# A change to a kernel

A Trainium2 kernel in raw Bass. Each change is traced through the code before it is run; then its result is given, and at the end why.

## The inputs

From the reference program:

~~~python
D_MODEL = 1024
BATCH = 1
SEQ = 256
DEPTH = 2
N_MIXERS = 2
RET_QK_DIM = 256
RET_HEADS = D_MODEL // RET_QK_DIM
RET_V_DIM = 2 * RET_QK_DIM
RET_QK = RET_HEADS * RET_QK_DIM
RET_V = RET_HEADS * RET_V_DIM
RET_CHUNK = 128
ROPE_BASE = 10000.0
DILATED_PAIRS = ((128, 1), (512, 4), (2048, 16))
ATT_GROUPS = 3
ATT_HEAD_DIM = 64
ATT_HEADS = D_MODEL // ATT_HEAD_DIM
ATT_GROUP_W = ATT_HEADS * ATT_HEAD_DIM
BAND_BLOCK = 128
NUM_BUCKETS = 32
MAX_DISTANCE = 2048
D_FF = ((8 * D_MODEL + 3 * 256 - 1) // (3 * 256)) * 256
DEEPNORM_ALPHA = (2 * DEPTH) ** 0.25
DEEPNORM_BETA = (8 * DEPTH) ** -0.25
LN_EPS = 1e-5
GN_EPS = 1e-5
D_MIX = D_MODEL
ATT_HEADS_2 = 8
ATT_HD = 64
D_ATT = ATT_HEADS_2 * ATT_HD
D_CONV = 256
CONV_GROUPS = 4
CONV_K = 31
D_RNN = 256
RNN_BLOCKS = 4
RNN_BD = D_RNN // RNN_BLOCKS
RNN_CONV_K = 4
RG_C = 8.0
Q_BLOCK = 128
EPS = 1e-6
Q0, Q1 = 0, D_ATT
K0, K1 = Q1, Q1 + D_ATT
V0, V1 = K1, K1 + D_ATT
F0, F1 = V1, V1 + ATT_HEADS_2
R0, R1 = C1, C1 + D_RNN
def setup_inputs(seed=0):
    out = dict(first_inputs(seed))
    for name, value in second_inputs(seed + 1).items():
        if name != "x":
            out[name + "_2"] = value
    return out
def setup_inputs(seed=0):
    import zlib
    import numpy as np
    out = dict(_drawn_inputs(seed))
    spreads = {}
    factors = {'rel_bias': 2.99,
     'norm1_g_2': 4.299,
     'conv_dw_b_2': 11.632,
     'conv_ln_g_2': 42.876,
     'conv_ln_b_2': 44.051,
     'rg_conv_b_2': 2.8,
     'rg_b_r_2': 24.07,
     'rg_b_i_2': 8.0,
     'norm2_g_2': 29.693,
     'final_g_2': 35.296}
    for name, (base, spread) in spreads.items():
        noise = np.random.default_rng([zlib.crc32(name.encode()), seed]).standard_normal(out[name].shape)
        drawn = base * np.exp(spread * noise) if base else spread * noise
        out[name] = __import__('jax').numpy.asarray(drawn.astype(out[name].dtype))
    for name, factor in factors.items():
        out[name] = (out[name] * factor).astype(out[name].dtype)
    return out
~~~

## The kernel

This version passes the check below. Parts that the changes do not touch are left out, as marked.

~~~python
from contextlib import ExitStack
import numpy as np
import concourse.bass as bass
from concourse import mybir
F32 = mybir.dt.float32
F32R = mybir.dt.float32r
U32 = mybir.dt.uint32
ACT = mybir.ActivationFunctionType
ALU = mybir.AluOpType
AX = mybir.AxisListType.X
P = 128
T = 256
D = 1024
DB = D // P
TILE = 1024
NC_T = T // P
# ... lines 17 to 54 left out
NCONST = 656
# ... lines 56 to 61 left out
NVEC = 276
def build(nc, stream, x_in, consts, ret_c, att_c, vecs, rg_w, keys, scratch, out):
    with ExitStack() as ctx:
        def sb(name, cols, dt=F32):
            return ctx.enter_context(nc.sbuf_tensor(name, [P, *cols], dt))
        def sem(name):
            return ctx.enter_context(nc.semaphore(name))
        arena = sb("arena", [32768])
        xr = sb("xr", [NC_T, D])
        xs = sb("xs", [DB, 2, T], F32R)
        xh, xl = xs[:, :, 0, :], xs[:, :, 1, :]
        with nc.sbuf_tensor("raw", [P, 4, TILE], F32) as raw:
            pass
        low = sb("wl", [4, DB, P], F32R)
        wl = [low[:, i, :, :] for i in range(4)]
        wh = [sb(f"wh{i}", [DB, P], F32R) for i in range(4)]
        mh, ml = sb("mh", [4, T], F32R), sb("ml", [4, T], F32R)
        cst = sb("cst", [NCONST])
        vec = sb("vec", [NVEC])
# ... lines 81 to 87 left out
        ps = ctx.enter_context(nc.psum_tensor("ps", [P, 8, 512], F32))
        ps_a, ps_t, ps_x = ps[:, 0:4, :], ps[:, 4:6, :], ps[:, 6:8, :]
        acc = ps_a.rearrange("p a (b t) -> p (a b) t", b=2)
# ... lines 91 to 100 left out
        ident, ones = cst[:, C_ID:C_ID + P], cst[:, C_ONE:C_ONE + P]
        flip, tri = cst[:, C_J:C_J + P], cst[:, C_MASK:C_MASK + P]
        iota, iota16 = cst[:, C_IOTA:C_IOTA + P], cst[:, C_I16:C_I16 + 16]
        zc, squares = ar(0, NC_T, D), ar(2048, D)
        ln_rows = ar(3072, 2, D)
        by_rstd, nst = ar(5120, NC_T, P), ar(5376, NC_T, 8)
        vec_rows = ar(6144, P)
        acc_rows = ps_a.rearrange("p (c h) n -> p c h n", c=NC_T)
        xr_halves = xr[:, :, :].rearrange("p c (h n) -> p c h n", h=2)
        zT = [ps[:, bank, at:at + T] for bank, at in
# ... lines 111 to 113 left out
        qk, vt, sg = ar(12288, 16, T), ar(16384, NC_T, RH * RV), ar(20480, RVB, T)
# ... lines 115 to 118 left out
        aq, ak, av = ar(8192, 24, T), ar(14336, 24, T), ar(20480, NC_T, G3 * D)
# ... lines 120 to 125 left out
        scores_at = [[ps[:, 3 * n:3 * n + 3, :].rearrange("p a b -> p (a b)")[:, 768 * s:768 * (s + 1)].rearrange(
# ... lines 127 to 131 left out
        ao = ar(0, DB, T)
        ast = ar(2048, 2, 8)
        q2, k2, v2 = ar(8192, 4, T), ar(9216, 4, T), ar(10240, NC_T, 512)
# ... lines 135 to 143 left out
        p2, o2 = ar(22144, 2, 384), ar(23296, DB, T)
# ... lines 145 to 147 left out
        sc = ar(28672, NC_T * H2, 2, P)
# ... lines 149 to 158 left out
        ee, ge = pick_part(0, 2, NC_T * H2, 16), pick_part(512, NC_T * H2, 16)
# ... lines 160 to 163 left out
        gd = pick_part(2176, 2, NC_T * H2)
        e1T, e2T, gT = (pickT[:, m, :] for m in range(3))
        oh = [t.rearrange("p a (b n) -> p (a b) n", b=2) for t in (mh, ml)]
        gated = [pick_part(512 * n, 4, P) for n in range(3)]
        raw_hid = [pick_part(1536 + T * n, T) for n in range(2)]
        hid = ar(0, NK, T)
        o_rows = ar(8192, NC_T, D)
# ... lines 171 to 177 stand in the diff
        n_acc0, n_half, n_row, n_mu, n_zc, n_std, n_by, n_turned, n_hi, n_lo, n_up = (
            sem(f"norm_{s}") for s in "first_chunk second_chunk_half residual mean centred std diagonal turned "
            "hi lo updated".split())
        rows_in_vec, rows_copied, rows_stored, ln_in = (
            sem(f"norm_rows_{s}") for s in "turned copied stored loaded".split())
        rope_mm, rope_done = sem("rope_mm"), sem("rope_done")
        r_s, r_sd, r_y, r_yg, r_sq, r_var, r_std, r_out = (
            sem(f"ret_{s}") for s in "scores decayed y gated squares var std out".split())
        f_mid = sem("ffn_mid")
        silu_done, q_scaled = sem("silu_of_sums_done"), sem("att_queries_scaled")
        b_vec, b_vecc, b_store = sem("bias_vec"), sem("bias_vec_copied"), sem("bias_stored")
        b_in = [sem(f"bias_in{n}") for n in range(4)]
        a_shared, a_s1 = sem("att_scores_bank_shared"), sem("att_scores1")
        a_s, a_b, a_m1, a_m, a_e, a_p, a_t, a_tc, a_o, a_oc, a_hi, a_lo = (
            sem(f"att_{s}") for s in "scores biased max1 max exp probs turned turned_copied out out_copied hi lo".split())
        z_done, cum_done = sem("forget_z"), sem("forget_cum")
        z_abs, z_ln = sem("forget_abs"), sem("forget_ln")
        cv_y, cv_mean, cv_cen, cv_sq, cv_var, cv_std, cv_n, cv_o = (
            sem(f"conv_{s}") for s in "y mean centred squares var std normed out".split())
        k_in = [sem(f"keys_in{j}") for j in range(4)]
        bd_in, xc_done, rg_mm, rg_sig, rates_in, rg_exp, rg_m2, rg_mult, rg_o = (
            sem(s) for s in "bd_in rnn_x rnn_mm rnn_sigmoid rnn_rates rnn_exp rnn_m2 rnn_mult rnn_out".split())
        sp_abs, sp_exp = sem("rate_abs"), sem("rate_exp")
        mask_in, rows_in = sem("mask_rounded"), sem("head_rows_in")
        cv_hi, cv_lo, rg_hi, rg_lo = sem("conv_hi"), sem("conv_lo"), sem("rnn_hi"), sem("rnn_lo")
        p_s, p_sc, pick_step, p_exp, p_e, p_t, p_tc = (
            sem(s) for s in "peer_scores peer_scores_copied peer_pick_step peer_exp "
            "peer_picked peer_turned peer_turned_copied".split())
        g_hot, g_gated = sem("peer_onehots"), sem("peer_gated_rows")
        g_mm, g_mul = sem("peer_gates"), sem("peer_weighted")
        g_put, g_late = sem("peer_gates_put"), sem("peer_late_weighted")
        o_ready, o_stored = sem("out_ready"), sem("out_stored")
        block = ctx.enter_context(nc.Block())
        NORMS = [("ln", "acc", V_LNG, V_LNB), ("ln", "acc", V_LNG + 8, V_LNB + 8),
                 ("ln", "acc", V_LNG + 16, V_LNB + 16), ("ln", "acc", V_LNG + 24, V_LNB + 24),
                 ("rms", None, V_N1, None), ("rms", "acc", V_N2, None),
                 ("rms", "acc", V_N1 + 8, None), ("rms", "acc", V_N2 + 8, None),
                 ("rms", "acc", V_FIN, None)]
        split_before = [8 * sum(j not in (3, 8) for j in range(k)) for k in range(10)]
        ln_before = [sum(m == "ln" for m, *_ in NORMS[:k]) for k in range(10)]
        acc_before = [sum(src == "acc" for _, src, _, _ in NORMS[:k]) for k in range(10)]
        row_before = [3 * sum(src is not None for _, src, _, _ in NORMS[:k]) for k in range(10)]
        def acc_tiles(k):
# ... lines 221 to 226 stand in the diff
                sp.dma_start(raw[:, slot, :], stream[bass.ds(g, 1), :, :].rearrange("a p n -> p (a n)")) \
                    .then_inc(raw_ready[slot], 16)
            def rows_behind(b):
                n = b - START["att"]
# ... lines 231 to 236 left out
                if h == 0 and g == 0:
                    sp.wait_ge(b_store, 16)
                    sp.wait_ge(n_up, 4)
                if h >= 4:
                    sp.wait_ge(a_b, h - 3)
                sp.dma_start(bs[h % 4][:, g, :], bass.AP(
                    scratch.tensor, (g * AH + h) * 384, [[1, P], [1, T]])).then_inc(b_in[h % 4], 16)
            def one_by_one(first, sources):
                for b, g in enumerate(sources, first):
                    sp.wait_ge(mm_done, b - 3)
                    load(b % 4, g)
                    rows_behind(b)
            def in_order(first, end):
                a, z = (first + 3) // 4, end // 4
                one_by_one(first, range(first, 4 * a))
                with sp.Fori(a, z) as i:
                    for s in range(4):
                        sp.wait_ge(mm_done, i * 4 + (s - 3))
                        load(s, i * 4 + s)
                one_by_one(4 * z, range(4 * z, end))
            def in_parts(first, parts):
# ... lines 258 to 265 stand in the diff
                    rows_behind(b)
            def value_parts(g, count):
                return [(g + j // 4 * 4, j % 4) for j in range(count)]
            def out_parts(g, order):
                return [(g + 4 * h, part) for part in order for h in range(2)]
# ... lines 271 to 277 left out
            for p in range(1, DB):
# ... lines 279 to 286 left out
                in_parts(g + 21, out_parts(g + 21, B_PARTS))
                in_order(g + 29, end)
            for n, (c, a, z) in enumerate(OUT_PIECES):
                sp.wait_ge(o_ready, n + 1)
                sp.dma_start(out[c * P:(c + 1) * P, a:z], o_rows[:, c, a:z]).then_inc(o_stored, 16)
# ... lines 292 to 298 stand in the diff
            def gains(k, first=None):
                for n in range(8):
                    if first is not None:
                        pool.wait_ge(mm_done, first + 3 * n)
                    pool.dma_start(ln_rows[:, n // 4, n % 4 * T:(n % 4 + 1) * T],
# ... lines 304 to 310 left out
            pool.dma_start(ac[0:33, :], att_c).then_inc(attc_in, 16)
# ... lines 312 to 334 left out
        def _(act):
# ... lines 336 to 341 left out
            def hi(b, i=None, body=0):
                if i is None and b >= TILES:
                    return
                n = 0 if i is None else i
                act.wait_ge(raw_ready[b % 4], 16 * (b // 4 + 1) + n * (4 * body))
                if b >= 4:
                    act.wait_ge(mm_done, (b - 3) + n * body)
                A(wh[b % 4][:, :, :], raw[:, b % 4, :].rearrange("p (a b) -> p a b", a=DB), ACT.Copy) \
                    .then_inc(w_hi, 1)
            def evacuate(g, e, dst, func=ACT.Copy, i=None, body=0, ebody=0, scale=1.0, bias=None,
# ... lines 352 to 355 left out
                if back:
                    src = src.rearrange("p (c t) -> p c t", c=NC_T)[:, :, ::-1]
                    dst = dst.rearrange("p (c t) -> p c t", c=NC_T)
                kw = {} if bias is None else {"bias": bias}
                A(dst, src, func, scale=scale, **kw).then_inc(evac, 1)
            def run(g0, e0, count, dst, **kw):
                func = kw.get("func", ACT.Copy)
                with act.Fori(0, count // 4) as i:
                    if func != ACT.Copy:
                        A(unused, ones[:, 0:1], func)
                    for j in range(4):
                        hi(g0 + j + 2, i, 4)
# ... lines 368 to 371 left out
            def values(g0, n0, count, dst):
                for m in range(count):
                    hi(g0 + m + 2)
                    if m % 4 == 3:
                        n = m // 4
                        act.wait_ge(mm_done, g0 + m + 1)
                        A(dst[:, 0, 512 * n:512 * (n + 1)], ps_a[:, 2 * ((n0 + n) % 2), :], ACT.Copy) \
                            .then_inc(v_rows[0], 1)
            def one(ap, n):
                return ap[:, bass.ds(n, 1), :].rearrange("p a b -> p (a b)")
            def pair_hi(src, u, i=None, step=0, tile=0, body=0):
# ... lines 383 to 386 left out
                A(mh[:, s:s + 2, :], src, ACT.Copy).then_inc(m_hi, 1)
            def norm(k, nxt=None, before=0, after=0):
                kind, source, gain, bias = NORMS[k]
                eps = vec[:, V_EPS1:V_EPS1 + 1] if kind == "ln" else vec[:, V_EPS2:V_EPS2 + 1]
                for n in range(before):
                    hi(nxt + n)
                A(unused, ones[:, 0:1], ACT.Sqrt)
                for c in range(NC_T):
                    if kind == "ln":
                        act.wait_ge(n_mu, 2 * ln_before[k] + c + 1)
                        link(A(squares, xr[:, c, :], ACT.Square, accum_out=nst[:, c, 2:3], bias=nst[:, c, 1:2]))
                    elif source is None:
                        act.wait_ge(n_up, 2 * ln_before[k - 1] + c + 1)
                        link(A(squares, xr[:, c, :], ACT.Square, accum_out=nst[:, c, 2:3]))
                    elif c == 0:
                        act.wait_ge(n_row, row_before[k] + 1)
                        link(A(squares, xr[:, c, :], ACT.Square, accum_out=nst[:, c, 2:3]))
# ... lines 404 to 411 left out
                    if c == 0 and k == 4:
                        hi(nxt + 1)
                for n in range(before, before + after):
                    hi(nxt + n)
                if k in (3, 8):
                    return
                for b in range(DB):
                    act.wait_ge(n_turned, split_before[k] + b + 1)
                    if kind == "ln":
# ... lines 421 to 438 stand in the diff
                    act.wait_ge(mm_done, m + 1)
                    link(A(v, ps_a[:, 2 * (h % 2), :], ACT.Copy, accum_out=nst[:, 0, 0:1]))
                    link(A(nst[:, 0, 1:2], nst[:, 0, 0:1], ACT.Copy, scale=-1.0 / RV))
                    A(v, v, ACT.Identity, bias=nst[:, 0, 1:2]).then_inc(v_rows[0], 1)
                    act.wait_ge(v_rows[0], h + 1)
            with act.Fori(0, 4) as i:
                for j in range(4):
                    hi(RET_QK + j + 2, i, 4)
            def ret_square(h):
# ... lines 448 to 450 left out
                A(rsq, acc[:, 4 * (h % 2):4 * (h % 2) + 4, :], ACT.Square).then_inc(r_sq, 1)
            def ret_std(h):
                act.wait_ge(r_var, h + 1)
                A(rstat[:, h % 2, 0, :], ps_x[:, 1, 0:T], ACT.Sqrt, bias=vec[:, V_EPS1:V_EPS1 + 1],
                  scale=1.0 / RV).then_inc(r_std, 1)
            for n in range(16):
                hi(RET_G + n + 2)
# ... lines 458 to 466 left out
            for j in range(12):
                hi(RET_O + j + 2)
# ... lines 469 to 472 left out
            for j in range(12, 14):
                hi(RET_O + j + 2)
            norm(0, START["ffn0"], 1, 1)
            def ffn(k):
                name = f"ffn{k}"
                g0, e0, u0 = START[name], EV[name], PAIR[name]
                def a_tiles(g, e, u, i=None):
                    for j in range(4):
                        hi(g + j + 2, i, 12)
# ... lines 482 to 487 left out
                for j in range(2):
                    hi(g0 + j + 2)
                for j in range(2):
                    silu_of_sum(e0 + j, j, fg[:, 0, j * T:(j + 1) * T])
                for j in range(2, 4):
                    hi(g0 + j + 2)
                pair(0, g0)
                with act.Fori(0, (FU - 1) // 2) as i:
                    A(unused, ones[:, 0:1], ACT.Silu)
                    for v in range(2):
                        b = g0 + 4 + 6 * v
                        a_tiles(b, e0 + 4 + 4 * v, v + 1, i)
                        hi(b + 4 + 2, i, 12)
                        pair(v + 1, b, i)
                        hi(b + 5 + 2, i, 12)
# ... lines 503 to 505 left out
            def att_tile(p, i):
                g, m = g0 + (24 + 6 * p if p else 0) + i, 8 * (i // 2) + p
                for b in range(g + 2, g + 3) if p or i > 1 else range(g + 2, g + 4 - 2 * i):
                    hi(b)
                if i % 2 == 0:
                    act.wait_ge(evac, e0 + 6 * p + i + 1)
                    A(aq[:, m, :].rearrange("p (c t) -> p c t", c=NC_T),
                      sums[:, i // 2 % 2, :].rearrange("p (c t) -> p c t", c=NC_T)[:, :, ::-1],
                      ACT.Copy, scale=HD ** -0.5).then_inc(q_scaled, 1)
            for i in range(6):
                att_tile(0, i)
                if i == 3:
                    act.wait_ge(b_vec, 1)
                    for g in range(G3):
                        A(bv[0:AH, g, :], ps_a[0:AH, g, 0:384], ACT.Copy).then_inc(b_vecc, 1)
            values(g0 + 6, 4, 24, av)
# ... lines 522 to 530 left out
            def turned(h):
                dst = turned_at[h % 2]
                act.wait_ge(a_t, h + 1)
                A(dst[:, 0:512], ps[:, turn_bank(h), :], ACT.Copy).then_inc(a_tc, 1)
                A(dst[:, 512:1024], ps[:, 6, :], ACT.Copy).then_inc(a_tc, 1)
                A(dst[:, 1024:1152], ps[:, 7, 0:P], ACT.Copy).then_inc(a_tc, 1)
            def outs(p):
                act.wait_ge(a_o, 2 * p + 2)
                A(ao[:, p, :].rearrange("p (c t) -> p c t", c=NC_T),
                  ps[:, 7, T:2 * T].rearrange("p (c t) -> p c t", c=NC_T)[:, :, ::-1], ACT.Copy).then_inc(a_oc, 2)
            def outs_hi(p):
                act.wait_ge(a_oc, 2 * p + 2)
                A((mh if p < 4 else xh)[:, p, :], ao[:, p, :], ACT.Copy).then_inc(a_hi, 1)
            for p in range(1, DB):
# ... lines 545 to 564 left out
            hi(g0 + 74)
            turned(13)
            hi(g0 + 75)
# ... lines 568 to 573 left out
            hi(g0 + 76)
            hi(g0 + 77)
            turned(14)
            hi(g0 + 78)
            turned(15)
            hi(g0 + 79)
# ... lines 580 to 585 left out
            for k in range(2):
                g0, e0 = START[f"b{k}"], EV[f"b{k}"]
                dsts = [(fz[0:H2, 0, :], ACT.Identity, {"bias": vec[0:H2, V_BF + k:V_BF + k + 1], "rows": H2})]
# ... lines 589 to 605 left out
                def turned2(h):
                    act.wait_ge(a_t, n0 + h + 1)
                    A(p2T[h % 2], ps_x[:, 0, 0:384], ACT.Copy).then_inc(a_tc, 1)
                def out2(j):
                    act.wait_ge(a_o, n0 + 2 * j + 2)
                    A(o2[:, j, :], ps_x[:, 1, 0:T], ACT.Copy).then_inc(a_oc, 2)
                def heads_hi(j):
                    act.wait_ge(a_oc, n0 + 2 * j + 2)
                    A((mh[:, 1 + j, :] if j < 3 else xh[:, 3, :]), o2[:, j, :], ACT.Copy).then_inc(a_hi, 1)
                for p in range(27):
# ... lines 616 to 620 left out
                    if p == 1:
                        A(ident_r, ident, ACT.Copy).then_inc(mask_in, 1)
                        A(tri_r, tri, ACT.Copy).then_inc(mask_in, 1)
# ... lines 624 to 626 left out
                    elif p == 5:
                        act.wait_ge(rg_mm, k + 1)
                        for b in range(2):
                            c = 2 * k + b
                            A(rr[:, b, :], ps_a[:, 0, b * T:(b + 1) * T], ACT.Sigmoid,
                              bias=vec[:, V_BR + c:V_BR + c + 1]).then_inc(rg_sig, 1)
                            A(ri[:, b, :], ps_a[:, 1, b * T:(b + 1) * T], ACT.Sigmoid,
                              bias=vec[:, V_BI + c:V_BI + c + 1]).then_inc(rg_sig, 1)
# ... lines 635 to 641 left out
                    elif p == 10:
                        act.wait_ge(mm_done, g0 + 11)
                        A(v2[:, 0, :], ps_a[:, 2, :], ACT.Copy).then_inc(v_rows[0], 1)
                    elif 13 <= p < 23 and p % 2:
# ... lines 646 to 653 left out
                        else:
                            act.wait_ge(rg_o, k + 1)
                            A(xh[:, 6:8, :], o2[:, 6:8, :], ACT.Copy).then_inc(rg_hi, 1)
# ... lines 657 to 669 left out
                    elif p == 25:
                        act.wait_ge(cv_n, k + 1)
                        for b in range(2):
                            c = 2 * k + b
                            A(o2[:, 4 + b, :], cy[:, b, :], ACT.Silu, scale=vec[:, V_CG + c:V_CG + c + 1],
                              bias=vec[:, V_CN + c:V_CN + c + 1]).then_inc(cv_o, 1)
                        act.wait_ge(cv_o, 2 * k + 2)
                        A(xh[:, 4:6, :], o2[:, 4:6, :], ACT.Copy).then_inc(cv_hi, 1)
# ... lines 678 to 704 left out
                for c in range(NC_T):
                    A(pickT[:, 0:3, c * P:(c + 1) * P], ps_x[:, c, 0:384].rearrange("p (a b) -> p a b", a=3),
                      ACT.Copy).then_inc(p_tc, 1)
# ... lines 708 to 730 left out
                def put_gates(n):
                    first = U_FREE + n + 1
                    act.wait_ge(g_mm, U_STEPS * k + n + 1)
                    A(hid[:, first:NK, 4 * n:4 * n + 4],
                      ps_a[:, n % 4, :].rearrange("p (t m) -> p m t", t=4)[:, first:NK, :], ACT.Copy).then_inc(g_put, 1)
# ... lines 736 to 738 left out
                for n in range(U_LATE):
                    hi(gu + U_FREE + n + 2)
# ... lines 741 to 750 left out
                with act.Fori(0, 31) as i:
                    for j in range(4):
                        hi(gv + j + 2, i, 4)
# ... lines 754 to 756 left out
                for j in range(124, 126):
                    hi(gv + j + 2)
# ... lines 759 to 763 left out
        def _(dve):
# ... lines 765 to 771 left out
            def lo(b, i=None, body=0):
                if i is None and b >= TILES:
                    return
                n = 0 if i is None else i
                dve.wait_ge(w_hi, b + 1 + n * body)
                V.tensor_tensor(wl[b % 4][:, :, :], raw[:, b % 4, :].rearrange("p (a b) -> p a b", a=DB),
                                wh[b % 4][:, :, :].bitcast(F32), ALU.subtract).then_inc(w_lo, 1)
# ... lines 779 to 781 left out
            def pair_lo(src, u, i=None, step=0):
# ... lines 783 to 785 left out
                V.tensor_tensor(ml[:, s:s + 2, :], src, mh[:, s:s + 2, :].bitcast(F32), ALU.subtract) \
                    .then_inc(m_lo, 1)
            def residual(k, c, halves):
                ln, h = NORMS[k][0] == "ln", slice(halves[0], halves[-1] + 1)
# ... lines 790 to 794 left out
            def norm(k, nxt=None, before=0, after=0, first_sum=None):
# ... lines 796 to 813 left out
                def centred(c):
# ... lines 815 to 817 left out
                    V.scalar_tensor_tensor(out=zc[:, c, :], in0=xr[:, c, :], scalar=nst[:, c, 1:2],
                                           in1=ln_rows[:, 0, :], op0=ALU.add, op1=ALU.mult).then_inc(n_zc, 1)
                def scaled(c):
                    dve.wait_ge(n_std, 2 * k + c + 1)
                    link(V.reciprocal(nst[:, c, 4:5], nst[:, c, 3:4]))
                    if split:
                        V.tensor_scalar(by_rstd[:, c, :], ident, nst[:, c, 4:5], None, ALU.mult).then_inc(n_by, 1)
                def updated(c):
                    V.scalar_tensor_tensor(out=xr[:, c, :], in0=zc[:, c, :], scalar=nst[:, c, 4:5],
                                           in1=ln_rows[:, 1, :], op0=ALU.mult, op1=ALU.add).then_inc(n_up, 1)
                def out_piece(c, a, z):
                    V.scalar_tensor_tensor(out=o_rows[:, c, a:z], in0=xr[:, c, a:z], scalar=nst[:, c, 4:5],
# ... lines 830 to 863 left out
                for b in range(DB):
                    dve.wait_ge(n_hi, split_before[k] + b + 1)
                    if ln:
                        V.scalar_tensor_tensor(out=xl[:, b, :], in0=zT[b], scalar=vec[:, bias + b:bias + b + 1],
                                               in1=xh[:, b, :].bitcast(F32), op0=ALU.add, op1=ALU.subtract) \
                            .then_inc(n_lo, 1)
                    else:
                        V.scalar_tensor_tensor(out=xl[:, b, :], in0=zT[b], scalar=vec[:, gain + b:gain + b + 1],
                                               in1=xh[:, b, :].bitcast(F32), op0=ALU.mult, op1=ALU.subtract) \
                            .then_inc(n_lo, 1)
                for n in range(before, before + after):
                    lo(nxt + n)
                if ln:
                    for n in range(3):
                        lo(nxt + 2 + n)
# ... lines 879 to 896 stand in the diff
            link(V.tensor_tensor(spw[:, 3, :], spw[:, 3, :], spw[:, 2, :], ALU.mult))
            link(V.tensor_tensor(spw[:, 4, :], spw[:, 3, :], spw[:, 3, :], ALU.mult))
            link(V.memset(spw[:, 5, :], 1.0 / 19))
            for n in range(17, 0, -2):
# ... lines 901 to 908 left out
            def values(g0, n0, count, dst):
                for m in range(count):
                    lo(g0 + m + 2)
                    if m % 4 == 3:
                        n = m // 4
                        dve.wait_ge(mm_done, g0 + m + 1)
# ... lines 915 to 921 stand in the diff
                    dve.wait_ge(mm_done, m + 1)
                    link(V.tensor_reduce(nst[:, 1, 0:1], bank, AX, ALU.add))
                    link(V.tensor_scalar(nst[:, 1, 1:2], nst[:, 1, 0:1], -1.0 / RV, None, ALU.mult))
                    V.tensor_scalar(v, bank, nst[:, 1, 1:2], None, ALU.add).then_inc(v_rows[1], 1)
                    dve.wait_ge(v_rows[1], h + 1)
            dve.wait_ge(retc_in, 16)
            cos, sin, t1, t2 = (v.rearrange("p (a t) -> p a t", a=2) for v in (
                rc[:, R_COS:R_COS + 512], rc[:, R_SIN:R_SIN + 512], rt[:, 0, :], rt[:, 1, :]))
            def rope(b):
# ... lines 931 to 933 left out
                link(V.tensor_tensor(t2, ps_x[:, b % 2, :].rearrange("p (a t) -> p a t", a=2), sin, ALU.mult))
                V.tensor_tensor(pair, t1, t2, ALU.add).then_inc(rope_done, 1)
                dve.wait_ge(rope_done, b + 1)
            def ret_decay(h):
# ... lines 938 to 940 left out
                V.tensor_tensor(sd[:, h % 2, :], ps_x[:, 0, 0:384], rc[:, R_D + 384 * h:R_D + 384 * (h + 1)],
# ... lines 942 to 945 left out
            def ret_gate(h):
                dve.wait_ge(r_y, h + 1)
                dve.wait_ge(silu_done, 4 * h + 4)
                V.tensor_tensor(ry[:, 4 * h:4 * h + 4, :], acc[:, 4 * (h % 2):4 * (h % 2) + 4, :],
# ... lines 950 to 960 left out
            for n in range(16):
# ... lines 962 to 987 left out
                elif n == 13:
                    ret_recip(3)
                    y3 = ry[:, 12:16, :]
                    V.tensor_tensor(y3, acc[:, 4:8, :], rstat[:, 1, 1, :].unsqueeze(1).to_broadcast([P, 4, T]),
# ... lines 992 to 1050 left out
            values(g0 + 6, 4, 24, av)
# ... lines 1052 to 1066 left out
            def att_max0(h):
                s, probs = h % 2, probs_at[h % 4]
                dve.wait_ge(a_s, h + 1)
                V.tensor_tensor_reduce(out=probs[:, 768:1152].rearrange("p (g j) -> p g j", g=G3),
                                       in0=ps[:, scores0_bank[h >= AH - 2][s], 0:384].rearrange(
# ... lines 1072 to 1079 left out
            def outs_lo(p):
                dve.wait_ge(a_hi, p + 1)
                high, low = (mh, ml) if p < 4 else (xh, xl)
                V.tensor_tensor(low[:, p, :], ao[:, p, :], high[:, p, :].bitcast(F32), ALU.subtract).then_inc(a_lo, 1)
# ... lines 1084 to 1118 left out
            for k in range(2):
# ... lines 1120 to 1168 left out
                def heads_lo(j):
                    dve.wait_ge(a_hi, DB + 4 * k + j + 1)
                    high, low = (mh[:, 1 + j, :], ml[:, 1 + j, :]) if j < 3 else (xh[:, 3, :], xl[:, 3, :])
                    V.tensor_tensor(low, o2[:, j, :], high.bitcast(F32), ALU.subtract).then_inc(a_lo, 1)
                def mixed_lo(hi_done, lo_done, first):
                    dve.wait_ge(hi_done, k + 1)
                    b = slice(first, first + 2)
                    V.tensor_tensor(xl[:, b, :], o2[:, b, :], xh[:, b, :].bitcast(F32), ALU.subtract).then_inc(lo_done, 1)
# ... lines 1177 to 1195 left out
                V.tensor_tensor(decay_r[32:32 + H2, :], z[5], decay_r[0:H2, :].bitcast(F32), ALU.subtract)                     .then_inc(cum_done, 1)
# ... lines 1197 to 1428 left out
        def _(pe):
# ... lines 1430 to 1440 left out
            def turn(k, c, b):
                src = zc if NORMS[k][0] == "ln" else xr
# ... lines 1443 to 1446 left out
            def tile_a(b, e, i=None, body=0, ebody=0, norm=None):
                wait_tile(b, i, body)
                wait_free(e, i, ebody)
                for c in range(DB):
                    if norm is not None:
                        pe.wait_ge(n_lo, split_before[norm] + c + 1)
                    ins = passes(ps_t[:, e % 2, 0:T], (wh[b % 4][:, c, :], wl[b % 4][:, c, :]),
                                 (xh[:, c, :], xl[:, c, :]), c == 0, c == DB - 1)
# ... lines 1455 to 1457 left out
            def tile_sums(b, e, i=None, body=0, ebody=0, norm=None):
                wait_tile(b, i, body)
                wait_free(e, i, ebody)
                for c in range(DB):
# ... lines 1462 to 1464 left out
                    ins = M(ps_t[:, e % 2, 0:T], wl[b % 4][:, c, :], xh[:, c, :], start=False, stop=(c == DB - 1),
# ... lines 1466 to 1469 left out
            def tile_b(b, u, j, first=False, last=False, i=None, body=0, ustep=0):
# ... lines 1471 to 1473 left out
                for c in range(NC_T):
                    t = slice(c * P, (c + 1) * P)
# ... lines 1476 to 1481 left out
            def last_tiles(b, slots):
                def block(n, c, h):
                    u, j = slots[n]
                    t = slice(c * P, (c + 1) * P)
# ... lines 1486 to 1503 left out
            def out_part(b, first, h, part, mixed, wait_part, kbs=(0, 1)):
                wait_tile(b, None, 0)
                wait_part(part)
                for kb in kbs:
                    high, low = mixed(2 * part + kb)
                    for c in range(NC_T):
                        t = slice(c * P, (c + 1) * P)
                        ins = passes(ps_a[:, 2 * c + h, :], (high[:, t], low[:, t]),
                                     (wh[b % 4][:, kb:DB:2, :], wl[b % 4][:, kb:DB:2, :]),
# ... lines 1513 to 1515 left out
            def last_parts(b, part, mixed, wait_part):
                def block(c, h):
                    t, w = slice(c * P, (c + 1) * P), (b + h) % 4
                    for kb in range(2):
                        high, low = mixed(2 * part + kb)
                        ins = passes(ps_a[:, 2 * c + h, :], (high[:, t], low[:, t]),
                                     (wh[w][:, kb:DB:2, :], wl[w][:, kb:DB:2, :]), False, kb == 1, skip=True)
# ... lines 1523 to 1527 left out
                block(0, 1).then_inc(n_acc0, 1)
                block(1, 0).then_inc(n_half, 1)
                block(1, 1).then_inc(mm_done, 2)
            def run(tile, g0, e0, count):
# ... lines 1532 to 1543 stand in the diff
                    for kb in range(2):
                        for c in range(NC_T):
                            d, t = 2 * (m % 4) + kb, slice(c * P, (c + 1) * P)
                            ins = passes(ps_a[:, 2 * (n % 2) + c, :], (xh[:, d, t], xl[:, d, t]),
                                         (wh[b % 4][:, kb:DB:2, :], wl[b % 4][:, kb:DB:2, :]),
                                         d == 0, d == DB - 1, skip=True)
                    ins.then_inc(mm_done, 1)
            def all_values(n):
                for c in range(NC_T):
                    pe.wait_ge(v_rows[c], n)
            def norm(k):
                kind, source = NORMS[k][0], NORMS[k][1]
                for c in range(NC_T):
                    pe.wait_ge(n_by, split_before[k] // 4 + c + 1)
                    if kind == "ln":
                        pe.wait_ge(n_zc, 2 * ln_before[k] + c + 1)
                    for b in (0, 1, 4, 5, 6, 7, 2, 3) if c == 0 else range(6):
# ... lines 1561 to 1576 stand in the diff
                if b >= 2:
                    pe.wait_ge(rope_done, b - 1)
                for j in range(2):
                    ins = M(ps_x[:, b % 2, j * T:(j + 1) * T], rc[:, R_ROT:R_ROT + P], qk[:, 2 * b + j, :],
                            start=True, stop=True)
                ins.then_inc(rope_mm, 1)
            def ret_scores(h):
# ... lines 1584 to 1587 left out
                for j in range(2):
                    dst = ps_x[:, 0, 0:T] if j == 0 else ps_x[:, 0, T:T + P]
# ... lines 1590 to 1593 left out
            def ret_values(h):
# ... lines 1595 to 1600 left out
                for b in range(4):
                    c0 = h * RV + b * P
                    dst = acc[:, 4 * (h % 2) + b, :]
# ... lines 1604 to 1606 left out
            def ret_var(h):
# ... lines 1608 to 1610 left out
                for b in range(4):
                    ins = M(ps_x[:, 1, 0:T], ones, rsq[:, b, :], start=(b == 0), stop=(b == 3))
# ... lines 1613 to 1668 left out
            for i in range(6):
                tile_sums(g0 + i, e0 + i, norm=1 if i == 0 else None)
                if i == 2:
                    pe.wait_ge(attc_in, 16)
# ... lines 1673 to 1677 left out
            values(g0 + 6, 4, 24)
            def att_scores1(p):
# ... lines 1680 to 1685 left out
                for n in range(3):
                    for s in range(2):
# ... lines 1688 to 1691 left out
                        ins = M(scores_at[p == DB - 1][s][:, g, :], aq[r:r + HD, m, P:T], ak[r:r + HD, m, :],
# ... lines 1693 to 1697 left out
            def att_scores0(p):
                pe.wait_ge(a_m1, 2 * p + 2)
                for g in range(G3):
                    for s in range(2):
                        r, m = 64 * s, 8 * g + p
                        ins = M(ps[:, scores0_bank[p == DB - 1][s], g * P:(g + 1) * P], aq[r:r + HD, m, 0:P],
# ... lines 1704 to 1706 left out
            def att_turn(h):
# ... lines 1708 to 1711 left out
                for g in range(2):
                    dst = ps[:, turn_bank(h), g * T:(g + 1) * T]
                    nc.tensor.transpose(dst[:, 0:P], probs[:, 768 + g * P:768 + (g + 1) * P], ident)
                    nc.tensor.transpose(dst[:, P:T], probs[:, g * T:g * T + P], ident)
                if h:
                    pe.wait_ge(a_tc, 3 * h - 1)
                nc.tensor.transpose(ps[:, 6, 0:P], probs[:, 1024:1152], ident)
                nc.tensor.transpose(ps[:, 6, P:T], probs[:, 2 * T:2 * T + P], ident)
                for g in range(2):
                    nc.tensor.transpose(ps[:, 6, T + g * P:T + (g + 1) * P], probs[:, g * T + P:(g + 1) * T], ident)
# ... lines 1722 to 1724 left out
                nc.tensor.transpose(ps[:, 7, 0:P], probs[:, 2 * T + P:3 * T], ident).then_inc(a_t, 1)
# ... lines 1726 to 1780 left out
            for k in range(2):
# ... lines 1782 to 1812 left out
                def att2_turn(h):
# ... lines 1814 to 1819 left out
                    nc.tensor.transpose(ps_x[:, 0, T:T + P], p2[:, s, P:T], ident).then_inc(a_t, 1)
# ... lines 1821 to 1850 left out
                def b_part(part):
                    if part < 2:
                        pe.wait_ge(a_lo, DB + 4 * k + 2 * part + 2)
# ... lines 1854 to 2056 left out
~~~

## The check

Each version is built for the chip and then run in the instruction-level simulator with its race detector on. The run must end, and the outputs must be finite and agree with the reference within bounds. A version can fail by a data race, a semaphore race, a deadlock, NaN or inf, wrong values, a read of memory that it has not written, or a refusal by the build. The simulator fills memory that was never written with NaN and refuses most reads of bytes that still belong to an earlier tile.

## Change 1, to the kernel above

~~~diff
--- before.py
+++ after.py
@@ -171,7 +171,8 @@
         raw_ready = [sem(f"raw_ready{i}") for i in range(4)]
         w_hi, w_lo, mm_done, evac = sem("w_hi"), sem("w_lo"), sem("mm_done"), sem("evac")
         m_hi, m_lo = sem("m_hi"), sem("m_lo")
-        const_in, vec_in, x_in_s, retc_in, attc_in = sem("const_in"), sem("vectors_in"), sem("x_in"), sem("retc_in"), sem("attc_in")
+        const_in, vec_in, ident_in, retc_in, attc_in = sem("const_in"), sem("vectors_in"), sem("identity_in"), sem("retc_in"), sem("attc_in")
+        x_in_s = [sem(f"x_in{g}") for g in range(4)]
         x_turned, x_hi, x_lo = sem("x_turned"), sem("x_hi"), sem("x_lo")
         v_rows = [sem(f"value_rows{c}") for c in range(NC_T)]
         dve_step, act_step = sem("dve_step"), sem("act_step")
@@ -221,6 +222,9 @@
             return [START["ffn0"], START["att"], START["ffn1"], START["b0"], 0,
                     START["b0"] + 29, START["b1"], START["b1"] + 29, TILES][k]
         OUT_PIECES = [(0, 0, D), (1, 0, D // 2), (1, D // 2, D)]
+        def x_piece(eng, g):
+            eng.dma_start(xr[:, :, T * g:T * (g + 1)], x_in.rearrange("(c p) d -> p c d", p=P)[:, :, T * g:T * (g + 1)]) \
+                .then_inc(x_in_s[g], 16)
         @block.sync
         def _(sp):
             def load(slot, g):
@@ -258,8 +262,8 @@
                 for b, (g, part) in enumerate(parts, first):
                     if b >= 4:
                         sp.wait_ge(mm_done, b - 3)
-                    elif b == 2:
-                        sp.wait_ge(x_in_s, 16)
+                    elif b in (1, 2):
+                        sp.wait_ge(x_in_s[b - 1], 16)
                     sp.dma_start(raw[:, b % 4, :].rearrange("p (m n) -> p m n", m=4),
                                  stream[bass.ds(g, 4), :, 2 * P * part:2 * P * (part + 1)].rearrange("m p n -> p m n")) \
                         .then_inc(raw_ready[b % 4], 16)
@@ -292,7 +296,8 @@
             sp.wait_ge(o_stored, 16 * len(OUT_PIECES))
         @block.gpsimd
         def _(pool):
-            pool.dma_start(xr[:, :, :], x_in.rearrange("(c p) d -> p c d", p=P)).then_inc(x_in_s, 16)
+            x_piece(pool, 2)
+            x_piece(pool, 3)
             pool.dma_start(vec[:, :], vecs).then_inc(vec_in, 16)
             pool.wait_ge(x_turned, 4)
             pool.dma_start(rc, ret_c).then_inc(retc_in, 16)
@@ -421,18 +426,22 @@
                         A(xh[:, b, :], zT[b], ACT.Identity, bias=vec[:, bias + b:bias + b + 1]).then_inc(n_hi, 1)
                     else:
                         A(xh[:, b, :], zT[b], ACT.Copy, scale=vec[:, gain + b:gain + b + 1]).then_inc(n_hi, 1)
-            act.dma_start(cst[:, :], consts).then_inc(const_in, 16)
-            hi(0)
-            hi(1)
+            act.dma_start(cst[:, 0:P], consts[:, 0:P]).then_inc(ident_in, 16)
+            x_piece(act, 0)
+            x_piece(act, 1)
+            act.dma_start(cst[:, P:], consts[:, P:]).then_inc(const_in, 16)
             for g in range(4):
+                hi(g)
                 act.wait_ge(x_turned, g + 1)
-                A(xh[:, 2 * g:2 * g + 2, :], acc[:, 2 * g:2 * g + 2, :], ACT.Copy).then_inc(x_hi, 1)
+                A(xh[:, 2 * g:2 * g + 2, :], ps[:, 4 + g, :].rearrange("p (b t) -> p b t", b=2), ACT.Copy) \
+                    .then_inc(x_hi, 1)
             act.wait_ge(rows_in_vec, 1)
             A(vec_rows[0:104, :], ps_x[0:104, 0, 0:P], ACT.Copy).then_inc(rows_copied, 1)
             act.wait_ge(sp_abs, 1)
             A(spw[:, 2, :], spw[:, 1, :], ACT.Exp, scale=-1.0).then_inc(sp_exp, 1)
             for m in range(16):
-                hi(m + 2)
+                if m >= 2:
+                    hi(m + 2)
                 if m % 4 == 3:
                     h = m // 4
                     v = vt[:, 0, RV * h:RV * (h + 1)]
@@ -879,18 +888,19 @@
                         first_sum(n)
                         if n:
                             updated(n - 1)
-            lo(0)
-            lo(1)
+            for g in range(4):
+                lo(g)
+                dve.wait_ge(x_hi, g + 1)
+                b = slice(2 * g, 2 * g + 2)
+                V.tensor_tensor(xl[:, b, :], ps[:, 4 + g, :].rearrange("p (b t) -> p b t", b=2),
+                                xh[:, b, :].bitcast(F32), ALU.subtract).then_inc(x_lo, 1)
+            dve.wait_ge(ident_in, 16)
             dve.wait_ge(const_in, 16)
             dve.wait_ge(vec_in, 16)
             V.tensor_tensor(head_rows[:, :], ident[:, 0:H2], ident[:, 32:32 + H2], ALU.add).then_inc(rows_in, 1)
             lam = vec[:, V_LAM:V_LAM + 4]
             link(V.tensor_scalar(spw[:, 0, :], lam, -1.0, None, ALU.mult))
             V.tensor_tensor(spw[:, 1, :], spw[:, 0, :], lam, ALU.max).then_inc(sp_abs, 1)
-            for g in range(4):
-                dve.wait_ge(x_hi, g + 1)
-                b = slice(2 * g, 2 * g + 2)
-                V.tensor_tensor(xl[:, b, :], acc[:, b, :], xh[:, b, :].bitcast(F32), ALU.subtract).then_inc(x_lo, 1)
             dve.wait_ge(sp_exp, 1)
             link(V.tensor_scalar(spw[:, 3, :], spw[:, 2, :], 2.0, None, ALU.add))
             link(V.reciprocal(spw[:, 3, :], spw[:, 3, :]))
@@ -915,7 +925,8 @@
                         V.tensor_copy(dst[:, 1, 512 * n:512 * (n + 1)], ps_a[:, 2 * ((n0 + n) % 2) + 1, :]) \
                             .then_inc(v_rows[1], 1)
             for m in range(16):
-                lo(m + 2)
+                if m >= 2:
+                    lo(m + 2)
                 if m % 4 == 3:
                     h = m // 4
                     v, bank = vt[:, 1, RV * h:RV * (h + 1)], ps_a[:, 2 * (h % 2) + 1, :]
@@ -1532,12 +1543,22 @@
                 with pe.Fori(0, count // 4) as i:
                     for j in range(4):
                         tile(g0 + j, e0 + j, i, 4, 4)
+            def turn_x(g):
+                pe.wait_ge(x_in_s[g], 16)
+                for j in range(2):
+                    for c in range(NC_T):
+                        b = 2 * g + j
+                        ins = nc.tensor.transpose(ps[:, 4 + g, j * T + c * P:j * T + (c + 1) * P],
+                                                  xr[:, c, b * P:(b + 1) * P], ident)
+                ins.then_inc(x_turned, 1)
             def values(g0, n0, count):
                 for m in range(count):
                     b, n = g0 + m, n0 + m // 4
+                    if b < 4:
+                        turn_x(b)
                     wait_tile(b, None, 0)
                     if b < 4:
-                        pe.wait_ge(x_lo, max(b + 1, 2))
+                        pe.wait_ge(x_lo, b + 1)
                     if m % 4 == 0 and m >= 8:
                         for c in range(NC_T):
                             pe.wait_ge(v_rows[c], n - 1)
@@ -1561,16 +1582,11 @@
                         if (c, b) == (0, 2) and source is not None:
                             pe.wait_ge(n_row, row_before[k] + 3)
                         turn(k, c, b)
+            pe.wait_ge(ident_in, 16)
+            values(0, 0, 16)
             pe.wait_ge(const_in, 16)
-            pe.wait_ge(x_in_s, 16)
-            for b in range(DB):
-                for c in range(NC_T):
-                    ins = nc.tensor.transpose(acc[:, b, c * P:(c + 1) * P], xr[:, c, b * P:(b + 1) * P], ident)
-                if b % 2:
-                    ins.then_inc(x_turned, 1)
             pe.wait_ge(vec_in, 16)
             nc.tensor.transpose(ps_x[0:104, 0, 0:P], vec[:, 0:104], ident).then_inc(rows_in_vec, 1)
-            values(0, 0, 16)
             pe.wait_ge(retc_in, 16)
             def rope(b):
                 pe.wait_ge(evac, 2 * b + 2)
~~~

### Trace

**1. The diff, hunk by hunk.**
- Semaphores: `x_in_s` becomes four semaphores, and `ident_in` is new.
- `x_piece(eng, g)`: loads columns 256g to 256g+255 of `xr` for both row chunks and adds 16 to `x_in_s[g]`.
- Sync queue: `in_parts` now waits `x_in_s[0]` at b=1 and `x_in_s[1]` at b=2.
- Pool queue: pieces 2 and 3 replace the whole load of `xr`.
- ACT: `cst` is loaded in two column parts with pieces 0 and 1 between them; `hi(0..3)` interleaves with the `xh` copies, now from PSUM banks 4 to 7; the `m` loop skips `hi(2)` and `hi(3)`.
- DVE: `lo(0..3)` interleaves with the `xl` subtractions, moved ahead of the constant waits; the `m` loop skips `lo(2)` and `lo(3)`.
- PE, values: `turn_x(b)` is new and runs for b<4; the `x_lo` wait becomes b+1.
- PE, start: waits `ident_in`, runs `values(0, 0, 16)`, and only then waits `const_in` and `vec_in` and makes the `rows_in_vec` transpose.

**2. Are the split loads complete, and does each reader wait for its own part?** Piece g covers feature blocks 2g and 2g+1. `turn_x(g)` reads `xr[:, c, b * P:(b + 1) * P]` with b = 2g+j. For g=0 that is columns 0 to 255, and for g=3 columns 768 to 1023. Each read stands behind `pe.wait_ge(x_in_s[g], 16)`, the full increment, which the Trainium skill's DMA page gives as the sign that all data has landed. Each semaphore has one DMA behind it, so no other increment can fill the count. The identity is in columns 0 to 127 if `C_ID` is 0; that constant is not printed. DVE waits for both `ident_in` and `const_in` before its first printed read of `ident`. The loads hold together on the printed lines.

**3. Can the sync queue stall on the new waits?** At b=1 it waits piece 0 and at b=2 piece 1. ACT starts both before `hi(0)`, and neither start waits for anything printed. The queue moves on.

**4. Do the new PSUM banks collide?** `turn_x(g)` writes bank 4+g. ACT reads that bank after `x_turned` ≥ g+1, and DVE reads it after `x_hi` ≥ g+1. While PE turns g=1 into bank 5, the other engines can only be on bank 4. The value products go to `ps_a[:, 2 * (n % 2) + c, :]`, with n=0 banks 0 and 1, with n=1 banks 2 and 3. The later `vec` transpose goes to `ps_x[0]`, bank 6, whose last reader is DVE at g=2; PE has by then passed `x_lo` ≥ 4. The new operands are legal: PE writes PSUM, and the DVE subtraction has one PSUM input and one SBUF input. No collision appears here.

**5. First four trips, all three engines.** ACT does `hi(0)`, then waits `x_turned` ≥ 1. PE at m=0 does `turn_x(0)`, raising `x_turned` to 1, then `wait_tile(0)` and `x_lo` ≥ 1. ACT copies `xh` blocks 0 and 1 (`x_hi` = 1), DVE after `lo(0)` subtracts (`x_lo` = 1), and PE multiplies (`mm_done` = 1). Trips 1 to 3 run the same way to `x_turned` = 4, `x_hi` = 4, `x_lo` = 4 and `mm_done` = 4. `hi(0..3)` has no `mm_done` wait, since that is guarded by `b >= 4`. The interleaving itself makes progress.

**6. What does ACT meet after g=3?** The next lines are unchanged:
`act.wait_ge(rows_in_vec, 1)`, then the copy into `vec_rows`, then `act.wait_ge(sp_abs, 1)`, then `for m in range(16)`. `hi(4)` stands at m=2 inside that loop, and the first `.then_inc(v_rows[0], 1)` at m=3. Both are therefore behind `rows_in_vec` ≥ 1 on ACT's own stream.

Who raises `rows_in_vec`? The only printed increment is PE's `nc.tensor.transpose(ps_x[0:104, 0, 0:P], vec[:, 0:104], ident).then_inc(rows_in_vec, 1)`. Before the change it preceded `values(0, 0, 16)`; now it follows it.

**7. Can PE finish `values(0, 0, 16)` without ACT's loop?** At m=4, `wait_tile(4)` is reached. Its body is left out; by its name it waits for tile 4's halves, which only `hi(4)` and `lo(4)` make. The argument need not rest on it. At m=8 the printed lines read `if m % 4 == 0 and m >= 8:` and `pe.wait_ge(v_rows[c], n - 1)`, with n = 0 + 8 // 4 = 2, so PE needs `v_rows[0]` ≥ 1 and `v_rows[1]` ≥ 1. The first increment of `v_rows[0]` is in ACT's loop at m=3, on the copy `A(v, v, ACT.Identity, ...)`.

The circle is: PE at m=8 at the latest needs `v_rows[0]` from ACT; ACT stands at `rows_in_vec` ≥ 1; that increment stands later in PE's own stream. Nothing breaks it.

**8. Does DVE offer another way round?** After `lo(3)` and the constants DVE raises `sp_abs`, then stops at `dve.wait_ge(sp_exp, 1)`. `sp_exp` comes from ACT's `ACT.Exp`, also after the `rows_in_vec` wait. So `lo(4)` and `v_rows[1]` are withheld as well. DVE is a second victim rather than a release.

**9. Do the other queues help?** Pool waits `x_turned` ≥ 4, which is met, and continues with loads; no printed pool line raises `rows_in_vec`. The sync queue at b=4 waits `mm_done` ≥ 1, which is met, and raw tiles 4 to 7 can arrive, but ACT does not reach them. Both run dry harmlessly.

**10. Weighing.** The loads, the bank choice and the first four interleaved tiles order correctly. The moved `rows_in_vec` transpose does not: its waiter on ACT stayed in front of the work that `values` consumes. The cycle depends on no timing, so every schedule meets it, soon after the fourth tile, and no race was found before it. The forecast is a deadlock with PE in `values(0, 0, 16)`, ACT on `rows_in_vec` and DVE on `sp_exp`.

Verdict before the run: it deadlocks (chance of passing: 2 in 100).

### Result

The version deadlocked.

~~~text
DeadlockException: Deadlock detected!
simulate(): machine quiescent with 54 timeline(s) still parked — deadlock:
  core 0 I-10183: parked on SemWait { wait: SyncWait { sync_type: semaphore, id: 105, ant_name: Some("w_lo"), wait_mode: sem_ge_imm, wait_value: Some(5), wait_reg: None }, receive_overhead_ns: 29 }
  core 0 I-10201: pa
~~~

## Trying a fix

Step 7 found this circle. The message's `w_lo` wait for 5 counts `lo(4)`, so likely PE stops at `wait_tile(4)`, before `v_rows`; the text is cut after I-10201. A repair must raise `rows_in_vec` after `x_lo` reaches 4 frees bank 6, yet before tile 4 is awaited.

~~~diff
--- before.py
+++ after.py
@@ -1557,4 +1557,8 @@
                     if b < 4:
                         turn_x(b)
+                    elif b == 4:
+                        pe.wait_ge(const_in, 16)
+                        pe.wait_ge(vec_in, 16)
+                        nc.tensor.transpose(ps_x[0:104, 0, 0:P], vec[:, 0:104], ident).then_inc(rows_in_vec, 1)
                     wait_tile(b, None, 0)
                     if b < 4:
@@ -1585,7 +1589,4 @@
             pe.wait_ge(ident_in, 16)
             values(0, 0, 16)
-            pe.wait_ge(const_in, 16)
-            pe.wait_ge(vec_in, 16)
-            nc.tensor.transpose(ps_x[0:104, 0, 0:P], vec[:, 0:104], ident).then_inc(rows_in_vec, 1)
             pe.wait_ge(retc_in, 16)
             def rope(b):
~~~

At b=4 PE has passed `x_lo` ≥ 4, so bank 6 is read out, and both loads it awaits are independent of PE. ACT then gets `rows_in_vec`, DVE gets `sp_exp`, and tile 4 follows. ACT's order before `rope` stays that of the passing kernel. The bank 6 write and the unprinted `C_ID` are the main risks; a second hidden fault in left-out lines is possible but looks unlikely. Chance of passing: 88 in 100.

The patched version passed the check.

The run confirms the cure in the simulator, `C_ID` at 0 included; it was not run on a chip. The split loads stay, but PE now awaits `const_in` and `vec_in` before tiles 4 to 15. "A repair must" is too strong: moving ACT's `rows_in_vec` wait and copy behind its `m` loop also breaks the circle, untested. Bank 6 is free at `x_lo` 3. ACT's order is not quite that of the passing kernel: `hi(2)` and `hi(3)` now stand ahead of the `vec_rows` copy, which still precedes the `m` loop. `wait_tile(4)` was guessed from left-out lines.

## Why change 1 failed

Each engine runs its own stream in order, and here the increment of `rows_in_vec` stands behind a wait that depends on it. In the first kernel the transpose preceded `values(0, 0, 16)`, which kept the circle open. A chip would hang too (not run); the Trainium skill's page on debugging hangs lists unsatisfiable semaphore waits as a cause.

The trace in hindsight. The forecast was right. Steps 6 to 8 decided it; step 7 rested on the printed `v_rows` wait at m=8 and named the unprinted `wait_tile(4)` as the likely earlier stop.

Step 4 is false in "the other engines can only be on bank 4": PE has passed `x_lo` ≥ 1 before `turn_x(1)`, so both readers have finished with bank 4. The conclusion stands.

Step 9 is false in "Both run dry harmlessly": at tile 8 sync needs `mm_done` ≥ 5, while it stays at 4, so sync parks as well. Step 2 left `C_ID` open; the patched version keeps that split and passes, which settles it in the simulator.

To carry over. When a producing instruction is moved later on one engine, find every wait for its semaphore and list what the waiting engine issues after it; if no other increment meets the wait, and the code now placed ahead of the producer needs any of that work, directly or through another engine, the streams deadlock.
